# Rotary partner rows for the four A-head query and key tiles moved from PE permutation matmuls to SBUF-to-SBUF DMAs, with a ScalarE copy into PSUM

A Trainium2 kernel in raw Bass, reviewed for correctness before it was run.

## The reference

~~~python
import jax, jax.numpy as jnp
from jax import lax
import numpy as np
D_MODEL = 1024
BATCH = 1
SEQ = 256
DEPTH = 2
DEC_BATCH = 1
DEC_SEQ = 32
PAST_LEN = 512
CHUNK = 64
HEAD_DIM = 64
A_HEADS = 4
IDX_HEADS = 8
IDX_DIM = 32
TOPK_MAX = 256
B_GROUPS = 4
B_CHUNK = 128
C_HEADS = 4
D_HEADS = 4
BRANCH_WIDTH = 4 * HEAD_DIM
N_BRANCH = 4
D_FF = 2816
CONV_W = 3
Q_BLOCK = 128
ROPE_THETA = 10000.0
EPS = 1e-6
F_BIAS_INIT = 2.0
IN_SIZES = (A_HEADS * HEAD_DIM, A_HEADS * HEAD_DIM, A_HEADS * HEAD_DIM,
            IDX_HEADS * IDX_DIM, IDX_DIM, IDX_HEADS,
            B_GROUPS * HEAD_DIM, B_GROUPS * HEAD_DIM,
            C_HEADS * HEAD_DIM, C_HEADS * HEAD_DIM, C_HEADS * HEAD_DIM, C_HEADS,
            D_HEADS * HEAD_DIM, D_HEADS * HEAD_DIM, D_HEADS * HEAD_DIM)
IN_COLS = sum(IN_SIZES)
kernel_name = 'hybrid_streaming_encoder_step'
def rms_norm(x, g):
    xf = x.astype(jnp.float32)
    y = xf * lax.rsqrt(jnp.mean(xf * xf, axis=-1, keepdims=True) + EPS)
    return (y * g.astype(jnp.float32)).astype(x.dtype)
def layer_norm(x, g, b):
    xf = x.astype(jnp.float32)
    xc = xf - jnp.mean(xf, axis=-1, keepdims=True)
    var = jnp.mean(xc * xc, axis=-1, keepdims=True)
    return (xc * lax.rsqrt(var + EPS) * g.astype(jnp.float32) + b.astype(jnp.float32)).astype(x.dtype)
def rope(x, pos):
    half = x.shape[-1] // 2
    inv = ROPE_THETA ** (-jnp.arange(half, dtype=jnp.float32) / half)
    ang = pos.astype(jnp.float32)[:, None] * inv[None, :]
    cos = jnp.cos(ang)[:, None, :]
    sin = jnp.sin(ang)[:, None, :]
    xf = x.astype(jnp.float32)
    x1, x2 = xf[..., :half], xf[..., half:]
    return jnp.concatenate([x1 * cos - x2 * sin, x2 * cos + x1 * sin], axis=-1).astype(x.dtype)
def split_cols(p):
    offsets = np.cumsum(np.array(IN_SIZES))[:-1]
    return jnp.split(p, [int(o) for o in offsets], axis=-1)
def to_blocks(a, block):
    b, t = a.shape[:2]
    return jnp.swapaxes(a.reshape(b, t // block, block, *a.shape[2:]), 0, 1)
def from_blocks(a):
    nb, b, blk = a.shape[:3]
    return jnp.swapaxes(a, 0, 1).reshape(b, nb * blk, *a.shape[3:])
def dsa_attend(q, qi, wi, q_pos, k, v, ki, n_sel):
    n_keys = k.shape[1]
    limit = (q_pos // CHUNK + 1) * CHUNK
    dots = jnp.einsum('bqhd,bsd->bqhs', qi.astype(jnp.float32), ki.astype(jnp.float32)) * IDX_DIM ** -0.5
    score = jnp.einsum('bqh,bqhs->bqs', wi.astype(jnp.float32) * IDX_HEADS ** -0.5, jax.nn.relu(dots))
    admissible = jnp.arange(n_keys)[None, :] < limit[:, None]
    score = jnp.where(admissible[None], score, -jnp.inf)
    _, idx = lax.top_k(score, n_sel)
    valid = idx < limit[None, :, None]
    gather = jax.vmap(lambda rows, ids: rows[ids])
    k_sel = gather(k, idx)
    v_sel = gather(v, idx)
    logits = jnp.einsum('bqhd,bqkhd->bhqk', q, k_sel).astype(jnp.float32) * HEAD_DIM ** -0.5
    logits = jnp.where(valid[:, None], logits, -jnp.inf)
    p = jax.nn.softmax(logits, axis=-1).astype(v.dtype)
    return jnp.einsum('bhqk,bqkhd->bqhd', p, v_sel)
def fox_attend(q, f_q, q_pos, k, v, f_k):
    n_keys = k.shape[1]
    s = jnp.einsum('bqhd,bshd->bhqs', q, k).astype(jnp.float32) * HEAD_DIM ** -0.5
    s = s + jnp.moveaxis(f_q, 2, 1)[..., None] - jnp.moveaxis(f_k, 2, 1)[:, :, None, :]
    causal = jnp.arange(n_keys)[None, :] <= q_pos[:, None]
    s = jnp.where(causal, s, -jnp.inf)
    p = jax.nn.softmax(s, axis=-1).astype(v.dtype)
    return jnp.einsum('bhqs,bshd->bqhd', p, v)
def sb_attend(q, q_pos, k, v):
    n_keys = k.shape[1]
    z = jnp.einsum('bqhd,bshd->bhqs', q, k).astype(jnp.float32) * HEAD_DIM ** -0.5
    strict = jnp.arange(n_keys)[None, :] < q_pos[:, None]
    log_keep = jnp.where(strict, jax.nn.log_sigmoid(-z), 0.0)
    later = lax.cumsum(log_keep, axis=3, reverse=True) - log_keep
    weight = jnp.where(strict, jnp.exp(jax.nn.log_sigmoid(z) + later), 0.0)
    return jnp.einsum('bhqs,bshd->bqhd', weight.astype(v.dtype), v)
def spatial_gate(u, v, w_s, b_s):
    n = v.shape[2]
    tri = jnp.tril(jnp.ones((n, n), dtype=bool))
    w = jnp.where(tri[None], w_s[:, :n, :n], 0).astype(v.dtype)
    bias = jnp.swapaxes(b_s[:, :n], 0, 1)[None, None, :, :, None].astype(v.dtype)
    return u * (jnp.einsum('gts,bnsgc->bntgc', w, v) + bias)
def token_mixers(h, w_in, f_bias, lnv_g, lnv_b, w_s, b_s, w_branch, w_gate, b_gate, w_out, past):
    B, T, _ = h.shape
    (a_q, a_k, a_v, a_qi, a_ki, a_w, b_u, b_v,
     c_q, c_k, c_v, c_f, d_q, d_k, d_v) = split_cols(h @ w_in)
    heads = lambda t: t.reshape(B, T, -1, HEAD_DIM)
    past_len = 0 if past is None else past[0].shape[1]
    pos = past_len + jnp.arange(T)
    q_a, k_a, v_a = rope(heads(a_q), pos), rope(heads(a_k), pos), heads(a_v)
    qi = rope(a_qi.reshape(B, T, IDX_HEADS, IDX_DIM), pos)
    ki = rope(a_ki[:, :, None, :], pos)[:, :, 0, :]
    u = jax.nn.gelu(b_u)
    v_b = layer_norm(jax.nn.gelu(b_v), lnv_g, lnv_b)
    n = min(T, B_CHUNK)
    o_b = spatial_gate(u.reshape(B, T // n, n, B_GROUPS, HEAD_DIM),
                       v_b.reshape(B, T // n, n, B_GROUPS, HEAD_DIM), w_s, b_s).reshape(B, T, BRANCH_WIDTH)
    q_c, k_c, v_c = heads(c_q), heads(c_k), heads(c_v)
    logf = jax.nn.log_sigmoid(c_f.astype(jnp.float32) + f_bias.astype(jnp.float32))
    q_d, k_d, v_d = heads(d_q), heads(d_k), heads(d_v)
    if past is None:
        n_sel = min(TOPK_MAX, T // 4)
        o_a = from_blocks(lax.map(
            lambda blk: dsa_attend(blk[0], blk[1], blk[2], blk[3], k_a, v_a, ki, n_sel),
            (to_blocks(q_a, CHUNK), to_blocks(qi, CHUNK), to_blocks(a_w, CHUNK), pos.reshape(-1, CHUNK))))
        f_all = lax.cumsum(logf, axis=1)
        o_c = from_blocks(lax.map(
            lambda blk: fox_attend(blk[0], blk[1], blk[2], k_c, v_c, f_all),
            (to_blocks(q_c, Q_BLOCK), to_blocks(f_all, Q_BLOCK), pos.reshape(-1, Q_BLOCK))))
        o_d = from_blocks(lax.map(
            lambda blk: sb_attend(blk[0], blk[1], k_d, v_d),
            (to_blocks(q_d, Q_BLOCK), pos.reshape(-1, Q_BLOCK))))
    else:
        (pk_a, pv_a, pki, pk_c, pv_c, plogf, pk_d, pv_d) = past
        cat = lambda old, new: jnp.concatenate([old, new], axis=1)
        n_sel = min(TOPK_MAX, (past_len + T) // 4)
        o_a = dsa_attend(q_a, qi, a_w, pos, cat(pk_a, k_a), cat(pv_a, v_a), cat(pki, ki), n_sel)
        f_all = lax.cumsum(cat(plogf.astype(jnp.float32), logf), axis=1)
        o_c = fox_attend(q_c, f_all[:, past_len:], pos, cat(pk_c, k_c), cat(pv_c, v_c), f_all)
        o_d = sb_attend(q_d, pos, cat(pk_d, k_d), cat(pv_d, v_d))
    branches = (o_a.reshape(B, T, -1), o_b, o_c.reshape(B, T, -1), o_d.reshape(B, T, -1))
    gates = jax.nn.sigmoid((h @ w_gate + b_gate).astype(jnp.float32)).astype(h.dtype)
    gates = gates.reshape(B, T, N_BRANCH, D_MODEL)
    merged = gates[:, :, 0] * (branches[0] @ w_branch[0])
    for i in range(1, N_BRANCH):
        merged = merged + gates[:, :, i] * (branches[i] @ w_branch[i])
    return merged @ w_out, (k_a, v_a, ki, v_b, k_c, v_c, logf, k_d, v_d)
def conv_ffn(h, w_up, w_conv, b_conv, w_down, prefix):
    T = h.shape[1]
    up = h @ w_up
    ext = jnp.concatenate([prefix.astype(up.dtype), up], axis=1)
    conv = ext[:, 0:T] * w_conv[0]
    for j in range(1, CONV_W):
        conv = conv + ext[:, j:j + T] * w_conv[j]
    conv = conv + b_conv
    gate, val = jnp.split(conv, 2, axis=-1)
    return (jax.nn.silu(gate) * val) @ w_down, ext[:, T:]
def trunk_layer(x, c, params, past, conv_prefix):
    (g1, g2, w_mod, b_mod, w_in, f_bias, lnv_g, lnv_b, w_s, b_s,
     w_branch, w_gate, b_gate, w_out, w_up, w_conv, b_conv, w_down) = params
    mod = jax.nn.silu(c) @ w_mod + b_mod
    shift1, scale1, gate1, shift2, scale2, gate2 = [m[:, None, :] for m in jnp.split(mod, 6, axis=-1)]
    h = rms_norm(x, g1) * (1 + scale1) + shift1
    y, rows = token_mixers(h, w_in, f_bias, lnv_g, lnv_b, w_s, b_s, w_branch, w_gate, b_gate, w_out, past)
    x = x + gate1 * y
    h = rms_norm(x, g2) * (1 + scale2) + shift2
    f, conv_state = conv_ffn(h, w_up, w_conv, b_conv, w_down, conv_prefix)
    x = x + gate2 * f
    return x, rows + (conv_state,)
def setup_inputs(seed: int = 0) -> dict:
    key = jax.random.key(seed)
    ks = iter(jax.random.split(key, 40))
    nrm = lambda shape, scale=1.0: scale * jax.random.normal(next(ks), shape, jnp.float32)
    kv = lambda h: (DEPTH, DEC_BATCH, PAST_LEN, h, HEAD_DIM)
    return {
        'x_prompt': nrm((BATCH, SEQ, D_MODEL)),
        'x_sample': nrm((DEC_BATCH, DEC_SEQ, D_MODEL)),
        'cache_a_k': nrm(kv(A_HEADS)),
        'cache_a_v': nrm(kv(A_HEADS)),
        'cache_a_kidx': nrm((DEPTH, DEC_BATCH, PAST_LEN, IDX_DIM)),
        'cache_c_k': nrm(kv(C_HEADS)),
        'cache_c_v': nrm(kv(C_HEADS)),
        'cache_c_logf': jax.nn.log_sigmoid(nrm((DEPTH, DEC_BATCH, PAST_LEN, C_HEADS)) + F_BIAS_INIT),
        'cache_d_k': nrm(kv(D_HEADS)),
        'cache_d_v': nrm(kv(D_HEADS)),
        'state_ffn_conv': nrm((DEPTH, DEC_BATCH, CONV_W - 1, 2 * D_FF)),
        'c_prompt': nrm((BATCH, D_MODEL)),
        'c_sample': nrm((DEC_BATCH, D_MODEL)),
        'norm1_g': 1.0 + nrm((DEPTH, D_MODEL), 0.05),
        'norm2_g': 1.0 + nrm((DEPTH, D_MODEL), 0.05),
        'w_mod': nrm((DEPTH, D_MODEL, 6 * D_MODEL), 0.5 * D_MODEL ** -0.5),
        'b_mod': nrm((DEPTH, 6 * D_MODEL), 0.02),
        'w_in': nrm((DEPTH, D_MODEL, IN_COLS), D_MODEL ** -0.5),
        'f_bias': F_BIAS_INIT + nrm((DEPTH, C_HEADS), 0.5),
        'lnv_g': 1.0 + nrm((DEPTH, BRANCH_WIDTH), 0.05),
        'lnv_b': nrm((DEPTH, BRANCH_WIDTH), 0.02),
        'w_spatial': nrm((DEPTH, B_GROUPS, B_CHUNK, B_CHUNK), B_CHUNK ** -0.5),
        'b_spatial': 1.0 + nrm((DEPTH, B_GROUPS, B_CHUNK), 0.1),
        'w_branch': nrm((DEPTH, N_BRANCH, BRANCH_WIDTH, D_MODEL), BRANCH_WIDTH ** -0.5),
        'w_gate': nrm((DEPTH, D_MODEL, N_BRANCH * D_MODEL), D_MODEL ** -0.5),
        'b_gate': nrm((DEPTH, N_BRANCH * D_MODEL), 0.02),
        'w_out': nrm((DEPTH, D_MODEL, D_MODEL), D_MODEL ** -0.5),
        'w_up': nrm((DEPTH, D_MODEL, 2 * D_FF), D_MODEL ** -0.5),
        'w_conv': nrm((DEPTH, CONV_W, 2 * D_FF), CONV_W ** -0.5),
        'b_conv': nrm((DEPTH, 2 * D_FF), 0.02),
        'w_down': nrm((DEPTH, D_FF, D_MODEL), D_FF ** -0.5),
        'final_g': 1.0 + nrm((D_MODEL,), 0.05),
    }
def reference(x_prompt, x_sample, cache_a_k, cache_a_v, cache_a_kidx, cache_c_k, cache_c_v, cache_c_logf,
              cache_d_k, cache_d_v, state_ffn_conv, c_prompt, c_sample, norm1_g, norm2_g, w_mod, b_mod, w_in,
              f_bias, lnv_g, lnv_b, w_spatial, b_spatial, w_branch, w_gate, b_gate, w_out, w_up, w_conv, b_conv,
              w_down, final_g):
    prefix = jnp.zeros((x_prompt.shape[0], CONV_W - 1, w_up.shape[-1]), x_prompt.dtype)
    xp, xs = x_prompt, x_sample
    rows_p, rows_s = [], []
    for l in range(DEPTH):
        params = (norm1_g[l], norm2_g[l], w_mod[l], b_mod[l], w_in[l], f_bias[l], lnv_g[l], lnv_b[l],
                  w_spatial[l], b_spatial[l], w_branch[l], w_gate[l], b_gate[l], w_out[l], w_up[l],
                  w_conv[l], b_conv[l], w_down[l])
        past = (cache_a_k[l], cache_a_v[l], cache_a_kidx[l], cache_c_k[l], cache_c_v[l], cache_c_logf[l],
                cache_d_k[l], cache_d_v[l])
        xp, new_p = trunk_layer(xp, c_prompt, params, None, prefix)
        xs, new_s = trunk_layer(xs, c_sample, params, past, state_ffn_conv[l])
        rows_p.append(new_p)
        rows_s.append(new_s)
    def stacked(rows, i):
        return jnp.stack([r[i] for r in rows], axis=0)
    y_prompt = rms_norm(xp, final_g)
    y_sample = rms_norm(xs, final_g)
    return (y_prompt, y_sample,
            stacked(rows_p, 0), stacked(rows_s, 0),
            stacked(rows_p, 1), stacked(rows_s, 1),
            stacked(rows_p, 2), stacked(rows_s, 2),
            stacked(rows_s, 3),
            stacked(rows_p, 4), stacked(rows_s, 4),
            stacked(rows_p, 5), stacked(rows_s, 5),
            stacked(rows_p, 6), stacked(rows_s, 6),
            stacked(rows_p, 7), stacked(rows_s, 7),
            stacked(rows_p, 8), stacked(rows_s, 8),
            stacked(rows_p, 9), stacked(rows_s, 9))
_drawn_inputs = setup_inputs
def setup_inputs(seed=0):
    import zlib
    import numpy as np
    out = dict(_drawn_inputs(seed))
    spreads = {}
    factors = {'cache_c_logf': 35.159,
     'cache_d_k': 3.746,
     'lnv_b': 2.939,
     'b_spatial': 3.341,
     'b_gate': 8.0,
     'b_conv': 6.968,
     'cache_c_k': 2.951}
    for name, (base, spread) in spreads.items():
        noise = np.random.default_rng([zlib.crc32(name.encode()), seed]).standard_normal(out[name].shape)
        drawn = base * np.exp(spread * noise) if base else spread * noise
        out[name] = __import__('jax').numpy.asarray(drawn.astype(out[name].dtype))
    for name, factor in factors.items():
        out[name] = (out[name] * factor).astype(out[name].dtype)
    return out
~~~

## The kernel before

This version passed the check below.

Parts that the change does not touch are left out, as marked.

~~~python
from contextlib import ExitStack
import concourse.bass as bass
from concourse import mybir
F32 = mybir.dt.float32
F32R = mybir.dt.float32r
ALU = mybir.AluOpType
ACT = mybir.ActivationFunctionType
X = mybir.AxisListType.X
P = 128
DM = 1024
DEPTH = 2
TP, TS = 256, 32
T = TP + TS
PAST = 512
HD = 64
NH = 4
IH = 8
IDX = 32
FF = 2816
KT = DM // P
FT = FF // P
SEL_P = (TP // 4) // 8
SEL_S = ((PAST + TS) // 4) // 8
EPS = 1e-6
MASKED = -1e30
INADMISSIBLE = -1e38
TAKEN = -3e38
AQI, AKI, MISC, BU, BV, DQ, DK, DV, AQ, AK, AV, CQ, CK, CV = 0, 2, 3, 4, 6, 8, 10, 12, 14, 16, 18, 20, 22, 24
NIN = 26
ROPED = (AKI, AQI, AQI + 1, AQ, AQ + 1, AK, AK + 1)
ROPED_EARLY = 3
SWAP_AT = {4: (0, 1, 2), 17: (3,), 18: (4,), 20: (5,), 21: (6,)}
SWAP_BANK = (4, 3, 5, 4, 4, 4, 4)
DOT_BANKS = (2, 3, 4, 6)
MOD_BANK = 5
FROW, WROW = 0, 32
F_AT, W_AT = 64, 96
PIECE = 1024
NMOD = 48
MOD_A = 16
MOD_A_PAIRS, MOD_PAIRS = MOD_A // 2, NMOD // 2
MOD_B_PAIRS = MOD_PAIRS - MOD_A_PAIRS
MOD_BLOCKS = NMOD // 4
Q_IN, Q_GATE, Q_BRANCH, Q_OUT, Q_UP = 0, 26, 58, 66, 74
Q_DOWN = Q_UP + 2 * FT
S_OUT, S_UP, S_DOWN = Q_OUT - 1, Q_UP - 1, Q_DOWN - 1
DOWN_SPLIT = (8, 7, 7)
BR_BANKS = (2, 3, 4, 6, 7)
IN_CHUNKS = ((0, 1), (1, 3), (3, 5), (5, 7), (7, 8), (8, 8))
UP_CHUNKS = ((0, 2), (2, 5), (5, 8))
BRANCHES = (1, 3, 2, 0)
NB = len(BRANCHES)
LATE = KT * (NB - 2) + 5
TILES = [("in", t) for t in range(NIN) if t != AKI]
for _b in range(NB):
    for _m in range(KT):
        TILES.append(("gate", _b, _m))
        if _b == NB - 1 and _m >= 4:
            TILES += [("branch", _g // KT, _g % KT) for _g in range(LATE - 1 + 3 * (_m - 4), LATE - 1 + 3 * (_m - 3))]
        elif _b:
            TILES.append(("branch", _b - 1, _m))
def late(tile):
# ... lines 63 to 67 left out
OUT_TILE = TURN0[-1]
DOWN_TILE = OUT_TILE + KT
GB = 9
LAST_GROUPS = {0: 2, 2: 5, 5: 8}
MERGED_AT = (2, 3, 6, 7, 4, 5, 0, 1)
def slot_of(tile):
    return tile[1] if tile[0] == "in" else NIN + KT * tile[1] + tile[2]
def in_no(t):
    return TILES.index(("in", t))
def gate_no(g):
# ... lines 78 to 97 left out
DIRECT = (5, 6, 7, *range(13, 18), *range(23, 32))
BULK = {31: (0, 5), 39: (8, 13), 49: (18, 23)}
TURNED = ((0, 1, 2, 3), (0, 1, 4, 5), (2, 3, 6, 7), (0, 1, 2, 3))
def mod_step(n):
    return 8 + 2 * n + (n >= MOD_B_PAIRS)
NSPLIT = Q_DOWN + KT * 3
NPIECE = NMOD + NSPLIT
NSTEP = NSPLIT - 1
RING = 4
AHEAD = 3
NI, NU = 6, 4
C_ID, C_ONE = 0, P
C_EPS = 2 * P
C_QS = C_EPS + 8
EARLY_CONST = C_QS + 32
C_PA, C_PI, C_ADM, C_CAUSAL, C_STRICT, C_STRICT1, C_SPAT, C_NTRI, C_NONE, C_REP = (EARLY_CONST + P * i for i in range(10))
C_COSA = C_REP + P
C_SINA, C_COSI, C_SINI = C_COSA + T, C_COSA + 2 * T, C_COSA + 3 * T
C_NEW = C_COSA + 4 * T
C_FR = C_NEW + TS
C_FL = C_FR + 2
C_HALF = C_FL + 2 * NH
NCONST = C_HALF + 2
V_LG, V_LB = 0, 2
V_GATE = 4
V_CONV = V_GATE + 32
V_CB = V_CONV + 3 * 2 * FT
V_ST = V_CB + 2 * FT
V_FB = V_ST + 4 * FT
V_BS = V_FB + 1
NVEC = V_BS + 2 * P
M_MOD, M_G1, M_G2, NMV = 0, NMOD, NMOD + KT, NMOD + 2 * KT
N_PROJ_STORES = 10
CC = T + 2
GAP = 2 + TP
UPB, SILB, PRODB = 0, 4, 6
def encoder(nc, x_fm, mod_first, mod_vecs, c_fm, stream, vecs, consts, final_g, keys_t, vals, kidx_t, logf_past, w_sp_t,
            y_fm, o_proj, o_ki, o_vb, o_logf, o_conv):
    with ExitStack() as ctx:
# ... lines 137 to 214 left out
        ctx.enter_context(nc.sbuf_tensor("fence", [P, top[0] - base + 64], mybir.dt.uint8))
        ps = ctx.enter_context(nc.psum_tensor("ps", [P, 8, 512], F32))
        flat = ps[:].rearrange("p b n -> p (b n)")
        def sem(name):
            return ctx.enter_context(nc.semaphore(name))
# ... lines 220 to 241 left out
        mod_read = signal("mod_read", MOD_PAIRS)
        hi_ready = signal("hi_ready", NSTEP)
        lo_ready = signal("lo_ready", NSTEP)
        piece_done = signal("piece_done", NSTEP + 24)
        rows_taken = signal("rows_taken", 2)
        rows_turned = signal("rows_turned", 2)
        mod_ready = signal("mod_ready", 2)
        squared = signal("squared", 2 * KT)
        squares_added = signal("squares_added", 2 * KT)
        sums_ready = signal("sums_ready", 2)
        rstd_guess = signal("rstd_guess", 2)
        x_scaled = signal("x_scaled", 2 * KT)
        h_scaled = signal("h_scaled", 2 * KT)
        hh_ready = signal("hh_ready", 2 * KT)
        hl_ready = signal("hl_ready", 2 * KT)
        uh_ready = signal("uh_ready", 2 * KT)
        ul_ready = signal("ul_ready", 2 * KT)
        in_scaled = signal("in_scaled", NI)
        up_scaled = signal("up_scaled", NU)
        up_shifted = signal("up_shifted", NU)
        swapped = signal("swapped", 7)
        roped = signal("roped", 7)
        w_turned = signal("w_turned", 1)
        ki_turned = signal("ki_turned", 1)
        ki_spread = signal("ki_spread", 1)
        f_moved = signal("f_moved", 1)
        w_read = signal("w_read", 1)
        gelued = signal("gelued", 1)
        mean_ready = signal("mean_ready", 1)
        centred = signal("centred", 1)
        centred_squared = signal("centred_squared", 1)
        var_ready = signal("var_ready", 1)
        b_guess = signal("b_guess", 1)
        vb_ready = signal("vb_ready", 1)
        vb_turned = signal("vb_turned", 1)
        vb_tok = signal("vb_tok", 1)
        spatial_masked = signal("spatial_masked", 1)
        spatial_ready = signal("spatial_ready", 1)
        b_gated = signal("b_gated", 2)
        v_turned = signal("v_turned", 3)
        v_tok = signal("v_tok", 3)
        z_masked = signal("z_masked", 3)
        z_log = signal("z_log", 3)
# ... lines 285 to 326 left out
        def upto(l, signal, k=None):
            n = per_layer[signal.name]
            return l * n + ((n if k is None else k) + start_at.get(signal.name, 0))
        def taken(l, tiles):
            return l * TILES2 + (tiles + 1)
        def slot_for(l, piece):
# ... lines 333 to 351 left out
        D_ROWS, C_ROWS, A_ROWS = range(3)
# ... lines 353 to 364 left out
        def _(sp):
# ... lines 366 to 375 left out
            for l in range(DEPTH):
                def load_piece(q):
# ... lines 378 to 380 left out
                    for tile, a, e, c in parts_of(q):
                        o = raw[:, slot, c * P:(c + e - a) * P]
                        if tile[0] == "half":
                            halves = lambda ap: ap.rearrange("p (k h n) -> p k h n", k=KT, h=2)
                            sp.dma_start(halves(raw[:, slot, :])[:, :, c, :],
                                         halves(stream[l, tile[1]])[:, :, 0, :]).then_inc(raw_loaded[slot], 16)
                        elif tile[0] == "branch":
                            w = stream[l, NMOD + NIN + 4 * KT + 2 * BRANCHES[tile[1]] + tile[2] // 4]
                            n = tile[2] % 4 * P
                            sp.dma_start(o.rearrange("p (k n) -> p k n", n=P),
                                         w.rearrange("p (k n) -> p k n", k=2)[:, a:e, n:n + P]).then_inc(raw_loaded[slot], 16)
                        else:
                            w = stream[l, tile[1] if tile[0] == "piece" else NMOD + NIN + KT * BRANCHES[tile[1]] + tile[2]]
                            sp.dma_start(o, w[:, a * P:e * P]).then_inc(raw_loaded[slot], 16)
                for q in range(RING + RING * l):
                    load_piece(q)
                if l == 0:
                    sp.dma_start(cst[:, EARLY_CONST:], consts[:, EARLY_CONST:]).then_inc(consts_loaded, 16)
                    sp.dma_start(fg[:], final_g).then_inc(consts_loaded, 16)
                sp.wait_ge(bank_free[0], taken(l, 0))
                sp.wait_ge(bank_free[1], taken(l, 0))
                sp.wait_ge(mod_ready, upto(l, mod_ready, 0))
                sp.dma_start(vec[:], vecs[l]).then_inc(vecs_loaded, 16)
                sp.dma_start(wsp[:], w_sp_t[l]).then_inc(vecs_loaded, 16)
                sp.dma_start(lfp[:], logf_past[l]).then_inc(vecs_loaded, 16)
                def out_rounds():
                    with sp.Fori(0, (NSTEP - S_OUT) // 4) as r:
                        for q in (S_OUT, S_OUT + 2):
                            sp.wait_ge(lo_ready, upto(l, lo_ready, r * 4 + (q - 2)))
                            for j in range(2):
                                slot = slot_for(l, q + j)
                                sp.dma_start(raw[:, slot, :], rounds[l, r * 2 + (NMOD + q + 1) // 2, j]).then_inc(raw_loaded[slot], 16)
                def load_mod(n):
                    sp.wait_ge(mod_read, upto(l, mod_read, n))
                    sp.dma_start(mraw[:], rounds[l, NIN // 2 + n].rearrange("s p n -> p s n")).then_inc(mod_loaded, 32)
                after = {piece_at(mod_step(n)) + 6: n + 1 for n in range(mod_pairs(l) - 1)}
                stores = dict(enumerate((AK, AV, CK, CV, DK, DV)))
                first_store = piece_at(33) + 6
                for q in range(RING, S_OUT):
                    if l == 0 or q >= 2 * RING:
                        load_piece(q)
                    if q == 5:
                        load_mod(0)
                    if q == 6:
                        sp.dma_start(kix[:], kidx_t[l]).then_inc(kix_loaded, 16)
                    if q == 7:
                        sp.dma_start(kvk[:], keys_t[l, 2]).then_inc(kv_d_loaded, 16)
                        sp.dma_start(kvv[:], vals[l, 2]).then_inc(kv_d_loaded, 16)
                    if q in after:
                        load_mod(after[q])
                    if q == piece_at(32) + 5:
                        sp.wait_ge(pv_done, upto(l, pv_done, 4))
                        sp.dma_start(kvk[:], keys_t[l, 1]).then_inc(kv_c_loaded, 16)
                        sp.dma_start(kvv[:], vals[l, 1]).then_inc(kv_c_loaded, 16)
                    if q == piece_at(41) + 5:
                        sp.wait_ge(pv_done, upto(l, pv_done, 8))
                        sp.dma_start(kvk[:], keys_t[l, 0]).then_inc(kv_a_loaded, 16)
                        sp.dma_start(kvv[:], vals[l, 0]).then_inc(kv_a_loaded, 16)
                    if q == first_store:
                        sp.wait_ge(roped, upto(l, roped))
                        sp.wait_ge(ki_spread, upto(l, ki_spread))
                        sp.wait_ge(f_ready, upto(l, f_ready))
                        sp.sem_inc(settled, 1)
                        sp.wait_ge(vb_ready, upto(l, vb_ready))
                        sp.dma_start(o_ki[l], proj[0:IDX, AKI, :]).then_inc(proj_stored, 16)
                        sp.dma_start(o_vb[l, 0], proj[:, BV, TP:T]).then_inc(proj_stored, 16)
                        sp.dma_start(o_vb[l, 1], proj[:, BV + 1, TP:T]).then_inc(proj_stored, 16)
                        sp.dma_start(o_logf[l], lf[0:NH, :]).then_inc(proj_stored, 16)
                    if 0 <= q - first_store < 6:
                        t = stores[q - first_store]
                        sp.dma_start(o_proj[l, q - first_store], proj[:, t:t + 2, :]).then_inc(proj_stored, 16)
                out_rounds()
# ... lines 453 to 500 left out
        def _(pe):
# ... lines 502 to 538 left out
            for l in range(DEPTH):
# ... lines 540 to 583 left out
                    return last
                def mixer_tile(n, out, terms, ready=None):
                    for i, (high, low) in enumerate(terms):
                        q, c = divmod(CHUNK0[n] + i, KT)
                        if i == 0 or c == 0:
                            pe.wait_ge(lo_ready, upto(l, lo_ready, q + 1))
                        if ready is not None:
                            pe.wait_ge(ready, upto(l, ready, i + 1))
                        slot, w = slot_for(l, q), slice(c * P, (c + 1) * P)
                        mm(out, whi[:, slot, w], high, start=(i == 0), stop=False)
                        mm(out, whi[:, slot, w], low, start=False, stop=False)
                        last = mm(out, wlo[:, slot, w], high, start=False, stop=(i == len(terms) - 1))
                    last.then_inc(piece_done, 1)
                pe.wait_ge(mod_ready, upto(l, mod_ready, 0))
                pe.sem_inc(settled, 1)
                def swap(n):
                    t = ROPED[n]
                    if l + n == 0:
                        pe.wait_ge(consts_loaded, 16 * 2)
                    i = in_no(MISC if t == AKI else t)
                    pe.wait_ge(bank_free[i % 2], taken(l, i // 2 + 1))
                    if n == 3:
                        pe.wait_ge(vb_tok, upto(l, vb_tok))
                    elif n > 3:
                        pe.wait_ge(roped, upto(l, roped, n))
                        if n == 5:
                            pe.wait_ge(v_tok, upto(l, v_tok, 1))
                    perm = C_PI if n < ROPED_EARLY else C_PA
                    if t == AKI:
                        mm(ps[0:IDX, SWAP_BANK[n], 0:T], cst[0:IDX, perm:perm + IDX], proj[0:IDX, MISC, :], start=True,
                           stop=True).then_inc(swapped, 1)
                        return
                    mm(ps[:, SWAP_BANK[n], 0:T], cst[:, perm:perm + P], proj[:, t, :], start=True, stop=True).then_inc(swapped, 1)
                def index_dots(n):
                    c, h = n // IH, n % IH
                    j, r = h // 4, 32 * (h % 4)
                    if n == 0:
                        pe.wait_ge(ki_spread, upto(l, ki_spread))
                        pe.wait_ge(roped, upto(l, roped, ROPED_EARLY))
                    elif n >= 4:
                        pe.wait_ge(scored, upto(l, scored, n - 3))
                    mm(ps[:, DOT_BANKS[n % 4], 0:(c + 1) * P], proj[r:r + 32, AQI + j, c * P:(c + 1) * P],
                       proj[r:r + 32, AKI, 0:(c + 1) * P], start=True, stop=True).then_inc(dots, 1)
                def sample_dots(j):
                    if j == 0:
                        pe.wait_ge(scored, upto(l, scored, 2 * IH))
                        pe.wait_ge(kix_loaded, upto(l, kix_loaded))
                    else:
                        pe.wait_ge(relued, upto(l, relued, 2 * IH + 1))
                    for r in range(0, P, TS):
                        mm(ps[r:r + TS, 2, :], proj[r:r + TS, AQI + j, TP:T], kix[r:r + TS, :], start=True, stop=True,
                           skip_group_check=True)
                    for r in range(0, P, TS):
                        i = mm(ps[r:r + TS, 3, 0:TS], proj[r:r + TS, AQI + j, TP:T], proj[r:r + TS, AKI, TP:T], start=True,
# ... lines 638 to 663 left out
                def b_spatial():
                    pe.wait_ge(vb_tok, upto(l, vb_tok))
                    pe.wait_ge(spatial_masked, upto(l, spatial_masked))
                    for c, (a, n) in enumerate(((0, P), (P, P), (TP, TS))):
# ... lines 668 to 725 left out
                def values(n, u):
                    pe.wait_ge(probs_tok, upto(l, probs_tok, 4 * n + u + 1))
                    if u == 0:
                        pe.wait_ge(ol_ready, upto(l, ol_ready, 2 + 2 * n))
                        pe.wait_ge(v_tok, upto(l, v_tok, 1 + n))
                    kw = dict(skip_group_check=True)
                    for j in (u - 1,) if u in (1, 2) else range(2):
# ... lines 733 to 751 left out
                def attend(n, k, q_t, k_t, v_t):
                    if k == 0:
                        pe.wait_ge(probs_tok, upto(l, probs_tok, 4 * n))
                        pe.wait_ge(roped, upto(l, roped))
                        pe.sem_inc(settled, 1)
                        turn_rows(v_t, 3, v_turned)
                    if k == 1:
                        pe.wait_ge(v_tok, upto(l, v_tok, 1 + n))
                        pe.wait_ge(f_ready, upto(l, f_ready))
                        prompt_logits(n, 0, q_t, k_t)
# ... lines 762 to 778 left out
                def branch_tile(q):
# ... lines 780 to 783 left out
                    if j < 0:
                        pe.wait_ge(bank_free[TURN0[q] % 2], taken(l, TURN0[q] // 2))
                    elif j == 0:
                        pe.wait_ge(ol_ready, upto(l, ol_ready))
                    elif j - len(BR_BANKS) >= 3:
                        pe.wait_ge(merged_l, upto(l, merged_l, j - len(BR_BANKS) - 2))
                    elif j >= len(BR_BANKS):
                        pe.wait_ge(late_added, upto(l, late_added, j - len(BR_BANKS) + 1))
                    mixer_tile(q, ps[:, branch_bank(q), 0:T],
                               [(oh[:, 2 * i + k, 0:T], ol[:, 2 * i + k, 0:T]) for k in range(2)])
                for q, tile in enumerate(TILES):
# ... lines 795 to 799 left out
                    if q < NI:
                        if l or q >= AHEAD:
                            pe.wait_ge(lo_ready, upto(l, lo_ready, q + 1))
                        else:
                            pe.wait_ge(hi_ready, upto(l, hi_ready, q + 1))
                        pe.wait_ge(bank_free[q % 2], taken(l, q // 2))
                        o = ps[:, q % 2, 0:CC]
                        if l == 0 and t == 0:
# ... lines 808 to 816 left out
                    else:
                        pe.wait_ge(bank_free[TURN0[q] % 2], taken(l, TURN0[q] // 2))
                        mixer_tile(q, ps[:, TURN0[q] % 2, 0:T], [(hh[:, k, 0:T], hl[:, k, 0:T]) for k in range(KT)],
                                   hl_ready if q == NI else None)
# ... lines 821 to 824 left out
                    if t == 6:
                        pe.wait_ge(roped, upto(l, roped, 1))
                        mm(ps[:, 4, 0:T], cst[0:IDX, C_REP:C_REP + P], proj[0:IDX, AKI, :], start=True, stop=True).then_inc(ki_turned, 1)
                    if t == 7:
                        pe.wait_ge(bank_free[in_no(MISC) % 2], taken(l, in_no(MISC) // 2 + 1))
                        for b, (a, n) in enumerate(((0, P), (P, P), (TP, TS))):
                            i = mm(ps[0:n, 7, 8 * b:8 * b + IH], proj[W_AT:W_AT + IH, MISC, a:a + n],
# ... lines 832 to 853 left out
                    if t == 19:
                        pe.wait_ge(scored, upto(l, scored))
                        pe.wait_ge(bank_free[0], taken(l, NIN // 2 - 5))
                        pe.wait_ge(bank_free[1], taken(l, NIN // 2 - 5))
                        pe.sem_inc(settled, 1)
                        pe.wait_ge(roped, upto(l, roped, 5))
                        turn_rows(DV, 3, v_turned)
                    if t == 20:
                        pe.wait_ge(v_tok, upto(l, v_tok, 1))
                        prompt_logits(D_ROWS, 0, DQ, DK)
                    if t == 22:
                        pe.wait_ge(roped, upto(l, roped))
                        turn_probs(D_ROWS, 0)
                        prompt_logits(D_ROWS, 1, DQ, DK)
# ... lines 868 to 892 left out
                for m in range(KT):
                    t = OUT_TILE + m
                    pe.wait_ge(lo_ready, upto(l, lo_ready, S_OUT + m + 1))
                    pe.wait_ge(bank_free[t % 2], taken(l, t // 2))
                    product(ps[:, t % 2, 0:T], slot_for(l, S_OUT + m), (1, 0, True, True), merged_terms,
                            merged_l if m == 0 else None).then_inc(piece_done, 1)
# ... lines 899 to 949 left out
                for m in range(KT):
                    k0 = 0
                    t = DOWN_TILE + m
                    pe.wait_ge(bank_free[t % 2], taken(l, t // 2))
                    for c in range(3):
                        n = 3 * m + c
# ... lines 956 to 966 left out
        def _(act):
            A = nc.scalar.activation
# ... lines 969 to 988 left out
            for l in range(DEPTH):
# ... lines 990 to 993 left out
                def high(q):
# ... lines 995 to 998 left out
                    else:
                        act.wait_ge(piece_done, upto(l, piece_done, 0))
                    A(whi[:, slot, :], raw[:, slot, :], ACT.Copy).then_inc(hi_ready, 1)
                def high_in_loop(r, q, k, step):
                    slot = slot_for(l, q)
                    act.wait_ge(raw_loaded[slot], loaded(l, q, r * (16 * step // RING)))
                    act.wait_ge(piece_done, upto(l, piece_done, r * step + k))
                    A(whi[:, slot, :], raw[:, slot, :], ACT.Copy).then_inc(hi_ready, 1)
                def split_pieces(a, b):
                    for q in range(a, b):
# ... lines 1009 to 1013 left out
                def square(m, tile):
                    act.wait_ge(bank_free[tile % 2], taken(l, tile // 2 + 1))
                    A(work[:, m, :] if m else ps[:, 7, 0:T], x[:, m, :], ACT.Square).then_inc(squared, 1)
                def u_high(n, m):
# ... lines 1018 to 1025 left out
                def norm_high(n, a, b):
                    h, src, w = (hh, work, T) if n == 1 else (oh, hup, CC)
                    for k in range(a, b):
                        act.wait_ge(h_scaled, upto(l, h_scaled, (n - 1) * KT + k + 1))
                        A(h[:, k, 0:w], src[:, k, :], ACT.Copy).then_inc(hh_ready, 1)
                def take_scaled(q):
                    t = TILES[q][1]
                    act.wait_ge(in_scaled, upto(l, in_scaled, q + 1))
                    for g, (a, b, c) in enumerate(((0, TP, 0), (TP, T, TP + 2))):
                        i = A(proj[:, t, a:b], ps[:, q % 2, c:c + b - a], ACT.Identity, scale=cst[:, C_QS + t:C_QS + t + 1],
                              bias=shifts[:, q, g:g + 1])
                    i.then_inc(bank_free[q % 2], 1)
                if l == 0:
                    high(0)
                    act.wait_ge(mod_ready, upto(0, mod_ready, 0))
                    A(oh[:, :, TP:TP + 2], mod[:, 0:KT, :], ACT.Copy).then_inc(first_gap, 1)
                    for q in range(1, AHEAD + 1):
                        high(q)
                else:
                    high(AHEAD)
                    root(1)
                    high(AHEAD + 1)
                for t in range(NI):
                    take_scaled(t)
                    if t + 1 + min(l, 1) < NI:
                        high(AHEAD + t + 1 + min(l, 1))
                    norm_high(1, *IN_CHUNKS[t])
                def take_proj(q, t, bank):
                    act.wait_ge(piece_done, upto(l, piece_done, q + 1))
                    A(proj[:, t, :], ps[:, bank, 0:T], ACT.Copy, scale=cst[:, C_QS + t:C_QS + t + 1]).then_inc(bank_free[bank], 1)
                def take_gate(q, b, m):
                    g, t = KT * b + m, TURN0[q]
                    act.wait_ge(piece_done, upto(l, piece_done, q + 1))
                    if g - GB >= KT:
                        act.wait_ge(weighted, upto(l, weighted, g - GB - KT + 1))
                    elif g >= GB:
                        n = TURN0[branch_no(g - GB)]
                        act.wait_ge(bank_free[n % 2], taken(l, n // 2 + 1))
                    v = V_GATE + KT * BRANCHES[b] + m
                    A(gb[:, g % GB, :], ps[:, t % 2, 0:T], ACT.Sigmoid if g in DIRECT else ACT.Identity,
                      bias=vec[:, v:v + 1]).then_inc(bank_free[t % 2], 1)
                def sigmoid(a, b):
                    for g in (b - 2, b - 1):
                        n = TURN0[gate_no(g)]
                        act.wait_ge(bank_free[n % 2], taken(l, n // 2 + 1))
                    for s, e in ((a, min(b, a // GB * GB + GB)), (a // GB * GB + GB, b)):
                        if s < e:
                            o = gb[:, s % GB:s % GB + e - s, :]
                            A(o, o, ACT.Sigmoid).then_inc(sigmoided, 1)
                def rows_out(sample_bank, taken_out):
                    A(vt[:, 0:2, :], ps[:, 4, :].rearrange("p (c n) -> p c n", c=2), ACT.Copy)
                    A(vt[0:TS, 2, :], ps[0:TS, sample_bank, 0:256], ACT.Copy).then_inc(taken_out, 1)
                def soft_log(out, in_, logged):
                    in_order(A(out, in_, ACT.Abs))
# ... lines 1080 to 1096 left out
                def take_out(j, t):
                    A(oh[:, t, 0:T], ps[:, 6 + j, 0:T], ACT.Copy).then_inc(oh_ready, 1)
                def exps(n, c):
                    u = 3 * (n - 1) + c
# ... lines 1101 to 1123 left out
                def attend(n, k, q_t):
                    if k == 1:
# ... lines 1126 to 1128 left out
                        if n == A_ROWS:
                            act.wait_ge(roped, upto(l, roped))
                        spread_queries(q_t)
                    if k == 2:
# ... lines 1133 to 1140 left out
                        probs_out(n, 2)
                    if k == 9:
                        probs_out(n, 3)
                    if k == 10:
                        act.wait_ge(pv_done, upto(l, pv_done, 4 * n + 4))
                        for j in range(2):
                            take_out(j, out_tile(n) + j)
                def merged_high(m):
                    act.wait_ge(merged, upto(l, merged, m + 1))
                    A(oh[:, MERGED_AT[m], 0:T], ps[:, branch_bank(branch_no(KT * (NB - 1) + m)), 0:T], ACT.Copy).then_inc(merged_h, 1)
                for q, tile in enumerate(TILES):
                    if q >= NI:
                        for p in split_at(q):
                            high(p)
                    if tile[0] == "branch":
                        if tile[1] == NB - 1 and tile[2] + 1 in LAST_GROUPS.values():
                            group = {e: a for a, e in LAST_GROUPS.items()}[tile[2] + 1]
                            for m in range(group, tile[2] + 1):
                                merged_high(m)
                        continue
                    t = slot_of(tile)
                    if 9 <= t < 13:
                        for n in range(4 * (t - 9), 4 * (t - 8)):
                            relu(n)
                    if t in (13, 15):
                        relu(2 * IH + (t - 13) // 2)
                    if t == 8:
                        for i in range(2):
                            act.wait_ge(bank_free[i], taken(l, (in_no(BV + 2) + 1 - i) // 2))
                        A(proj[:, BU:BU + 4, :], proj[:, BU:BU + 4, :], ACT.Gelu_apprx_tanh).then_inc(gelued, 1)
                        exp_and_log()
                    if t == 12:
                        act.wait_ge(centred, upto(l, centred))
                        A(scr[:], proj[:, BV:BV + 2, :], ACT.Square).then_inc(centred_squared, 1)
                    if t == 13:
                        act.wait_ge(var_ready, upto(l, var_ready))
                        in_order(A(rstd[:], ps[:, 7, 0:T], ACT.Ln, scale=1.0 / 256, bias=eps))
                        A(rstd[:], rstd[:], ACT.Exp, scale=-0.5).then_inc(b_guess, 1)
                    if t == 14:
                        fx = fl8[0:8, 0, :]
                        act.wait_ge(vecs_loaded, upto(l, vecs_loaded))
                        act.wait_ge(f_moved, upto(l, f_moved))
                        in_order(A(fx, fl8[0:8, 1, :], ACT.Abs, bias=vec[0:8, V_FB:V_FB + 1]))
                        in_order(A(fx, fx, ACT.Exp, scale=-1.0))
                        A(fx, fx, ACT.Ln, bias=1.0).then_inc(f_log, 1)
                    if t == 17:
                        act.wait_ge(vb_turned, upto(l, vb_turned))
                        rows_out(7, vb_tok)
                    if t == 20:
                        for j in range(2):
# ... lines 1191 to 1256 left out
                def up_tile(p, odd, g, r):
# ... lines 1258 to 1268 left out
                    ends = ps[:, bank:bank + 1, TP:TP + 68].rearrange("p o (s c) -> p o s c", s=2)[:, :, :, 0:2]
                    A(tail[:, at(g * FT)], ends, ACT.Copy).then_inc(tap_ready, 1)
                    if r is not None:
                        q = S_UP + 2 * odd + 4 + g + RING
# ... lines 1273 to 1278 left out
                def product_high(p, odd):
                    act.wait_ge(product_ready, upto(l, product_ready, p + 1))
                    A(fah[:, bass.ds(p, 1), :] if not isinstance(p, int) else fah[:, p:p + 1, :],
                            ps[:, PRODB + odd:PRODB + odd + 1, 0:CC], ACT.Copy).then_inc(fah_ready, 1)
                act.wait_ge(proj_stored, upto(l, proj_stored))
                act.wait_ge(tail_stored, upto(l, tail_stored, 0))
# ... lines 1285 to 1323 left out
        def _(dve):
            V = nc.vector
# ... lines 1326 to 1393 left out
            for l in range(DEPTH):
# ... lines 1395 to 1436 left out
                def add_back(m, tile, gate_at, cols):
                    for g, ((a, b), c) in enumerate(zip(((0, TP), (TP, T)), cols)):
                        i = V.scalar_tensor_tensor(x[:, m, a:b], ps[:, tile % 2, c:c + b - a], mod[:, gate_at + m, g:g + 1],
                                                   x[:, m, a:b], ALU.mult, ALU.add)
                    i.then_inc(bank_free[tile % 2], 1)
                def u_low(n, m, tile):
                    dve.wait_ge(bank_free[tile % 2], taken(l, tile // 2 + 1))
                    if m:
                        dve.wait_ge(ul_ready, upto(l, ul_ready, (2 - n) * KT + m))
# ... lines 1446 to 1459 left out
                def rotate(n):
                    t, b = ROPED[n], SWAP_BANK[n]
                    cos, sin = (C_COSI, C_SINI) if n < ROPED_EARLY else (C_COSA, C_SINA)
                    dve.wait_ge(swapped, upto(l, swapped, n + 1))
                    if t == AKI:
                        k = slice(0, IDX)
                        V.tensor_tensor(ps[k, b, 0:T], ps[k, b, 0:T], cst[k, sin:sin + T], ALU.mult)
                        in_order(V.tensor_tensor(scr[k, n % 2, :], proj[k, MISC, :], cst[k, cos:cos + T], ALU.mult))
                        V.tensor_tensor(proj[k, AKI, :], ps[k, b, 0:T], scr[k, n % 2, :], ALU.add).then_inc(roped, 1)
                        return
                    V.tensor_tensor(ps[:, b, 0:T], ps[:, b, 0:T], cst[:, sin:sin + T], ALU.mult)
                    in_order(V.tensor_tensor(scr[:, n % 2, :], proj[:, t, :], cst[:, cos:cos + T], ALU.mult))
                    V.tensor_tensor(proj[:, t, :], ps[:, b, 0:T], scr[:, n % 2, :], ALU.add).then_inc(roped, 1)
                def spread_key():
                    dve.wait_ge(ki_turned, upto(l, ki_turned))
# ... lines 1475 to 1598 left out
                def weigh(b, m):
# ... lines 1600 to 1603 left out
                    if g in DIRECT:
                        gate = TURN0[gate_no(g)]
                        dve.wait_ge(bank_free[gate % 2], taken(l, gate // 2 + 1))
                    else:
                        dve.wait_ge(sigmoided, upto(l, sigmoided, (1, 3, 4)[b]))
                    if b == 0:
                        V.tensor_tensor(sums_m[:, m, :], y, gb[:, g % GB, :], ALU.mult).then_inc(bank_free[TURN0[n] % 2], 1)
                    else:
                        V.tensor_tensor(y, y, gb[:, g % GB, :], ALU.mult).then_inc(weighted, 1)
                def add_up(b, m):
                    n, before = branch_no(KT * b + m), branch_no(KT * (b - 1) + m)
# ... lines 1615 to 1618 left out
                    else:
                        dve.wait_ge(bank_free[TURN0[before] % 2], taken(l, TURN0[before] // 2 + 1))
                    if b == NB - 1:
                        V.tensor_tensor(y, y, sums_m[:, m, :], ALU.add).then_inc(merged, 1)
                    elif late(TILES[n]) >= 0:
                        V.tensor_tensor(sums_m[:, m, :], y, sums_m[:, m, :], ALU.add).then_inc(late_added, 1)
                    else:
                        V.tensor_tensor(sums_m[:, m, :], y, sums_m[:, m, :], ALU.add).then_inc(bank_free[TURN0[n] % 2], 1)
                def last_branch(a, e):
                    for m in range(a, e):
# ... lines 1629 to 1638 left out
                for tile in TILES:
# ... lines 1640 to 1655 left out
                    if t == 8:
                        dve.wait_ge(w_turned, upto(l, w_turned))
                        V.tensor_scalar(small[:, 16:32], ps[:, 7, 0:16], (IDX * IH) ** -0.5, None, ALU.mult)
                        V.tensor_scalar(small[0:TS, 32:40], ps[0:TS, 7, 16:24], (IDX * IH) ** -0.5, None, ALU.mult).then_inc(w_read, 1)
                        dve.wait_ge(w_read, upto(l, w_read))
                    if t == 7:
# ... lines 1662 to 1698 left out
                    if t == 12:
                        V.tensor_copy(fl8[0:8, 1, :], proj[F_AT:F_AT + 8, MISC, :]).then_inc(f_moved, 1)
                    if t == 15:
                        dve.wait_ge(f_moved, upto(l, f_moved))
# ... lines 1703 to 1784 left out
                for b in range(2):
                    dve.wait_ge(bank_free[b], taken(l, DOWN_TILE // 2))
                V.memset(ps[:, 0:2, 0:2], 0.0).then_inc(pads_ready, 1)
                dve.wait_ge(rstd_guess, upto(l, rstd_guess, 2))
# ... lines 1789 to 1863 left out
CONV_LINKS = 4
_OUTS = [("y_fm", (P, KT, T)), ("o_proj", (DEPTH, 6, P, 2, T)), ("o_ki", (DEPTH, IDX, T)), ("o_vb", (DEPTH, 2, P, TS)),
# ... lines 1866 to 1964 left out
def kernel(**inputs):
# ... lines 1966 to 1970 left out
    args = [nc.dram_tensor(k, v.shape, mybir.dt.from_np(v.dtype), kind="ExternalInput").ap() for k, v in a.items()]
    args += [nc.dram_tensor(n, shape, F32, kind="ExternalOutput").ap() for n, shape in _OUTS]
# ... lines 1973 to 1985 left out
~~~

## The change

The change takes four fp32 permutation matmuls per layer off TensorE. For the A-head query and key tiles, SP swaps the 32-row halves of each 64-row head with four DMAs into slots 3 to 6 of `gb`, which are idle until the gates start. ScalarE then copies the swapped tile into PSUM bank 4 and signals `swapped`, so VectorE's `rotate` runs as before. The index tiles keep the matmul route at slot 4.

~~~diff
--- before.py
+++ after.py
@@ -28,9 +28,10 @@
 AQI, AKI, MISC, BU, BV, DQ, DK, DV, AQ, AK, AV, CQ, CK, CV = 0, 2, 3, 4, 6, 8, 10, 12, 14, 16, 18, 20, 22, 24
 NIN = 26
 ROPED = (AKI, AQI, AQI + 1, AQ, AQ + 1, AK, AK + 1)
 ROPED_EARLY = 3
-SWAP_AT = {4: (0, 1, 2), 17: (3,), 18: (4,), 20: (5,), 21: (6,)}
+SWAP_AT = {4: (0, 1, 2)}
+PARTNER_AT = {18: 3, 19: 4, 21: 5, 22: 6}
 SWAP_BANK = (4, 3, 5, 4, 4, 4, 4)
 DOT_BANKS = (2, 3, 4, 6)
 MOD_BANK = 5
 FROW, WROW = 0, 32
@@ -259,8 +260,9 @@
         in_scaled = signal("in_scaled", NI)
         up_scaled = signal("up_scaled", NU)
         up_shifted = signal("up_shifted", NU)
         swapped = signal("swapped", 7)
+        partners_loaded = signal("partners_loaded", 4 * 4 * 16)
         roped = signal("roped", 7)
         w_turned = signal("w_turned", 1)
         ki_turned = signal("ki_turned", 1)
         ki_spread = signal("ki_spread", 1)
@@ -409,8 +411,14 @@
                             sp.wait_ge(lo_ready, upto(l, lo_ready, r * 4 + (q - 2)))
                             for j in range(2):
                                 slot = slot_for(l, q + j)
                                 sp.dma_start(raw[:, slot, :], rounds[l, r * 2 + (NMOD + q + 1) // 2, j]).then_inc(raw_loaded[slot], 16)
+                def move_partners(n):
+                    t = ROPED[n]
+                    sp.wait_ge(bank_free[in_no(t) % 2], taken(l, in_no(t) // 2 + 1))
+                    for r in range(0, P, 64):
+                        for a, b in ((r, r + 32), (r + 32, r)):
+                            sp.dma_start(gb[a:a + 32, n, :], proj[b:b + 32, t, :]).then_inc(partners_loaded, 16)
                 def load_mod(n):
                     sp.wait_ge(mod_read, upto(l, mod_read, n))
                     sp.dma_start(mraw[:], rounds[l, NIN // 2 + n].rearrange("s p n -> p s n")).then_inc(mod_loaded, 32)
                 after = {piece_at(mod_step(n)) + 6: n + 1 for n in range(mod_pairs(l) - 1)}
@@ -427,8 +435,11 @@
                         sp.dma_start(kvk[:], keys_t[l, 2]).then_inc(kv_d_loaded, 16)
                         sp.dma_start(kvv[:], vals[l, 2]).then_inc(kv_d_loaded, 16)
                     if q in after:
                         load_mod(after[q])
+                    for n in range(ROPED_EARLY, len(ROPED)):
+                        if q == in_no(ROPED[n]) + 8:
+                            move_partners(n)
                     if q == piece_at(32) + 5:
                         sp.wait_ge(pv_done, upto(l, pv_done, 4))
                         sp.dma_start(kvk[:], keys_t[l, 1]).then_inc(kv_c_loaded, 16)
                         sp.dma_start(kvv[:], vals[l, 1]).then_inc(kv_c_loaded, 16)
@@ -601,20 +612,13 @@
                     if l + n == 0:
                         pe.wait_ge(consts_loaded, 16 * 2)
                     i = in_no(MISC if t == AKI else t)
                     pe.wait_ge(bank_free[i % 2], taken(l, i // 2 + 1))
-                    if n == 3:
-                        pe.wait_ge(vb_tok, upto(l, vb_tok))
-                    elif n > 3:
-                        pe.wait_ge(roped, upto(l, roped, n))
-                        if n == 5:
-                            pe.wait_ge(v_tok, upto(l, v_tok, 1))
-                    perm = C_PI if n < ROPED_EARLY else C_PA
                     if t == AKI:
-                        mm(ps[0:IDX, SWAP_BANK[n], 0:T], cst[0:IDX, perm:perm + IDX], proj[0:IDX, MISC, :], start=True,
+                        mm(ps[0:IDX, SWAP_BANK[n], 0:T], cst[0:IDX, C_PI:C_PI + IDX], proj[0:IDX, MISC, :], start=True,
                            stop=True).then_inc(swapped, 1)
                         return
-                    mm(ps[:, SWAP_BANK[n], 0:T], cst[:, perm:perm + P], proj[:, t, :], start=True, stop=True).then_inc(swapped, 1)
+                    mm(ps[:, SWAP_BANK[n], 0:T], cst[:, C_PI:C_PI + P], proj[:, t, :], start=True, stop=True).then_inc(swapped, 1)
                 def index_dots(n):
                     c, h = n // IH, n % IH
                     j, r = h // 4, 32 * (h % 4)
                     if n == 0:
@@ -1052,8 +1056,13 @@
                     norm_high(1, *IN_CHUNKS[t])
                 def take_proj(q, t, bank):
                     act.wait_ge(piece_done, upto(l, piece_done, q + 1))
                     A(proj[:, t, :], ps[:, bank, 0:T], ACT.Copy, scale=cst[:, C_QS + t:C_QS + t + 1]).then_inc(bank_free[bank], 1)
+                def take_partner(n):
+                    act.wait_ge(partners_loaded, upto(l, partners_loaded, (n - ROPED_EARLY + 1) * 4 * 16))
+                    if n > ROPED_EARLY:
+                        act.wait_ge(roped, upto(l, roped, n))
+                    A(ps[:, SWAP_BANK[n], 0:T], gb[:, n, :], ACT.Copy).then_inc(swapped, 1)
                 def take_gate(q, b, m):
                     g, t = KT * b + m, TURN0[q]
                     act.wait_ge(piece_done, upto(l, piece_done, q + 1))
                     if g - GB >= KT:
@@ -1158,8 +1167,10 @@
                             for m in range(group, tile[2] + 1):
                                 merged_high(m)
                         continue
                     t = slot_of(tile)
+                    if t in PARTNER_AT:
+                        take_partner(PARTNER_AT[t])
                     if 9 <= t < 13:
                         for n in range(4 * (t - 9), 4 * (t - 8)):
                             relu(n)
                     if t in (13, 15):
~~~

## The check

The check is the build for the chip, then a run in the instruction-level simulator with its race detector on. The run must end, and the outputs must be finite and agree with the reference within bounds. The ways it can end:

A. it passes
B. a data race: two accesses to the same memory (SBUF, PSUM or DRAM) that nothing orders, a PSUM bank conflict among them
C. a semaphore race: a wait that different increments can meet, or an increment or clear that is not ordered with a wait and can change what the wait sees
D. deadlock or hang: instructions wait on each other for ever, whether the build finds the cycle, the simulator stops, or the run times out
E. NaN or inf turns up in an output or on the way
F. wrong values: finite, but they differ from the reference by more than the check allows
G. a read of memory that was never written or still holds another tile's data, or an access out of bounds
H. the build refuses the kernel: no space, an operand or instruction that the hardware rules do not allow, or a check of the builder such as low-precision accumulation
I. the chip stops the program with an error

## The review, before the run

**Layout and values.** HD is 64, so a rotary half is 32 rows. The pairs `(r, r + 32), (r + 32, r)` for r = 0 and 64 cover all 128 rows. The source is the scaled `proj`, as it was for the matmul. This matches the old route if `C_PA` is an unsigned swap and the sign lives in `C_SINA`. The name suggests that, but the table is not shown.

**`proj` tile.** ACT writes it, and SP waits `bank_free[in_no(t) % 2]` at `in_no(t) // 2 + 1`, the same test `swap` used. `rotate` overwrites it only after `swapped`, which follows the `partners_loaded` wait. That is safe if the wait really proves that all four DMAs have landed.

**`gb[:, 3..6]`.** Gates first write these slots at slot 26 and later, on ACT, after ACT's own reads. The previous layer's gate reads precede this layer's projections. Any aliasing of `gb` is in lines not shown.

**Bank 4.**
- n=3 follows `rows_out(7, vb_tok)` at ACT slot 17, but only in ACT order, which may not be enough.
- n=4 and n=6 wait `roped` for the preceding rotation.
- n=5 also needs ACT's read of the turned DV rows. PE turns them at slot 19 and wants `v_tok` at slot 20, so `rows_out` presumably sits at ACT slot 20, before the copy at 21.
- PE returns to the bank behind `roped` 5 at slot 19 and all of `roped` at slot 22. Both waits remain.

**`swapped`.** PE gives 3 and ACT gives 4, still 7 per layer. PE's three come at slot 4, far earlier than ACT's.

**Deadlock.**
- `in_no` of AQ, AQ+1, AK, AK+1 is 13, 14, 15, 16, so the moves are issued at SP q = 21, 22, 23, 24.
- q=23 first runs `load_mod(6)`, which needs the modulation pair of slot 18. That pair appears to be PE work and does not need ACT's slot-18 copy.
- q=21 likewise needs the slot-16 pair.
- Ring loads need low splits 17 to 20, which should run ahead of the rotations that depend on them.
- VectorE's rotate call sites are hidden. If they are driven by `SWAP_AT`, four rotations vanish and `roped` stops at 3.

**`partners_loaded`, the least trusted place.** Each move posts 4 × 16 = 64 on one semaphore. ACT waits at the intermediate totals 64, 128, 192 and 256: `(n - ROPED_EARLY + 1) * 4 * 16`. A threshold identifies its group only if the next group cannot be issued before the wait is met.

SP never waits for a group to land or to be read. Take n=5 and n=6:
- After issuing n=5 at q=23, SP reaches q=24.
- There it needs the ring slot of piece 20 and `bank_free[0]` for tile 16.
- ACT takes tile 16 at slot 17. Low split 20 belongs to about slot 18.
- Both normally precede `take_partner(5)` at ACT slot 21 and the rotation after it.

So n=6 may be in flight while ACT waits for 192. Three DMAs of n=5 plus one of n=6 also make 128 + 64 = 192, and one quarter of `gb[:, 5, :]` may then be missing.

The pair n=3 and n=4, at q=21 and 22, has the same shape. It is ordered only if rotation 3 comes before low split 20 on VectorE.

The Trainium skill, "DMA: Bandwidth & Descriptors", says that one queue does not give completion order and that DMAs in flight on a shared semaphore can fill each other's count. The rest of the kernel avoids this, with `raw_loaded[slot]` per ring slot and separate `kv_d`, `kv_c` and `kv_a` semaphores. One semaphore per partner tile, or a wait on the previous `swapped` before the next move, would close it.

**Build.** The copies are fp32 to fp32 on legal 32-row ranges. ScalarE writes four-byte words to PSUM. One semaphore is added.

Chances: A 25%, B 6%, C 48%, D 11%, E 1%, F 4%, G 2%, H 2%, I 1%.

Forecast: C.

## The result

The version failed with a semaphore race.

~~~text
SemaphoreRace: Activation (I-8198) waits for semaphore $150 partners_loaded >= 64, which can be met by SP (I-190) (incremented it to 16), SP (I-191) (incremented it to 32), SP (I-192) (incremented it to 48), SP (I-193) (incremented it to 64) and also by SP (I-197) (incremented it to 80), SP (I-198) (incremented it to 96), SP (I-199) (incremented it to 112), SP (I-200) (incremented it to 128): on hardware the wait may pass after either.
~~~

## The repair

A later version passed the same check. Against the failing version:

~~~diff
--- before.py
+++ after.py
@@ -255,19 +255,19 @@
         h_scaled = signal("h_scaled", 2 * KT)
         hh_ready = signal("hh_ready", 2 * KT)
         hl_ready = signal("hl_ready", 2 * KT)
         uh_ready = signal("uh_ready", 2 * KT)
         ul_ready = signal("ul_ready", 2 * KT)
         in_scaled = signal("in_scaled", NI)
         up_scaled = signal("up_scaled", NU)
         up_shifted = signal("up_shifted", NU)
         swapped = signal("swapped", 7)
-        partners_loaded = signal("partners_loaded", 4 * 4 * 16)
+        partner_loaded = [signal(f"partner_loaded{n}", 4 * 16) for n in range(ROPED_EARLY, len(ROPED))]
         roped = signal("roped", 7)
         w_turned = signal("w_turned", 1)
         ki_turned = signal("ki_turned", 1)
         ki_spread = signal("ki_spread", 1)
         f_moved = signal("f_moved", 1)
         w_read = signal("w_read", 1)
         gelued = signal("gelued", 1)
         mean_ready = signal("mean_ready", 1)
         centred = signal("centred", 1)
@@ -411,19 +411,19 @@
                             sp.wait_ge(lo_ready, upto(l, lo_ready, r * 4 + (q - 2)))
                             for j in range(2):
                                 slot = slot_for(l, q + j)
                                 sp.dma_start(raw[:, slot, :], rounds[l, r * 2 + (NMOD + q + 1) // 2, j]).then_inc(raw_loaded[slot], 16)
                 def move_partners(n):
                     t = ROPED[n]
                     sp.wait_ge(bank_free[in_no(t) % 2], taken(l, in_no(t) // 2 + 1))
                     for r in range(0, P, 64):
                         for a, b in ((r, r + 32), (r + 32, r)):
-                            sp.dma_start(gb[a:a + 32, n, :], proj[b:b + 32, t, :]).then_inc(partners_loaded, 16)
+                            sp.dma_start(gb[a:a + 32, n, :], proj[b:b + 32, t, :]).then_inc(partner_loaded[n - ROPED_EARLY], 16)
                 def load_mod(n):
                     sp.wait_ge(mod_read, upto(l, mod_read, n))
                     sp.dma_start(mraw[:], rounds[l, NIN // 2 + n].rearrange("s p n -> p s n")).then_inc(mod_loaded, 32)
                 after = {piece_at(mod_step(n)) + 6: n + 1 for n in range(mod_pairs(l) - 1)}
                 stores = dict(enumerate((AK, AV, CK, CV, DK, DV)))
                 first_store = piece_at(33) + 6
                 for q in range(RING, S_OUT):
                     if l == 0 or q >= 2 * RING:
                         load_piece(q)
@@ -1052,21 +1052,25 @@
                 for t in range(NI):
                     take_scaled(t)
                     if t + 1 + min(l, 1) < NI:
                         high(AHEAD + t + 1 + min(l, 1))
                     norm_high(1, *IN_CHUNKS[t])
                 def take_proj(q, t, bank):
                     act.wait_ge(piece_done, upto(l, piece_done, q + 1))
                     A(proj[:, t, :], ps[:, bank, 0:T], ACT.Copy, scale=cst[:, C_QS + t:C_QS + t + 1]).then_inc(bank_free[bank], 1)
                 def take_partner(n):
-                    act.wait_ge(partners_loaded, upto(l, partners_loaded, (n - ROPED_EARLY + 1) * 4 * 16))
-                    if n > ROPED_EARLY:
+                    act.wait_ge(partner_loaded[n - ROPED_EARLY], upto(l, partner_loaded[n - ROPED_EARLY]))
+                    if n == ROPED_EARLY:
+                        act.wait_ge(vb_tok, upto(l, vb_tok))
+                    else:
                         act.wait_ge(roped, upto(l, roped, n))
+                        if n == 5:
+                            act.wait_ge(v_tok, upto(l, v_tok, 1))
                     A(ps[:, SWAP_BANK[n], 0:T], gb[:, n, :], ACT.Copy).then_inc(swapped, 1)
                 def take_gate(q, b, m):
                     g, t = KT * b + m, TURN0[q]
                     act.wait_ge(piece_done, upto(l, piece_done, q + 1))
                     if g - GB >= KT:
                         act.wait_ge(weighted, upto(l, weighted, g - GB - KT + 1))
                     elif g >= GB:
                         n = TURN0[branch_no(g - GB)]
                         act.wait_ge(bank_free[n % 2], taken(l, n // 2 + 1))
~~~

## Why

**The fault.** All sixteen partner DMAs of a layer count on one semaphore, and ACT waits on it at intermediate totals:

- `sp.dma_start(gb[a:a + 32, n, :], proj[b:b + 32, t, :]).then_inc(partners_loaded, 16)`
- `act.wait_ge(partners_loaded, upto(l, partners_loaded, (n - ROPED_EARLY + 1) * 4 * 16))`

For n = 3 the total is (3 - 3 + 1) * 4 * 16 = 64. With 256 increments per layer, a wait of 64 belongs to layer 0. The message reports that wait: `partners_loaded >= 64`. SP I-190 to I-193, ending at 64, are therefore the four DMAs for n = 3. I-197 to I-200, ending at 128, are those for n = 4.

**How the groups overlap.** `in_no(AQ)` is 13 and `in_no(AQ + 1)` is 14, so SP issues the moves at q = 21 and q = 22. Inside `move_partners` the second move waits only that tile 14 has left its PSUM bank: `sp.wait_ge(bank_free[in_no(t) % 2], taken(l, in_no(t) // 2 + 1))`. That says nothing about whether the first group has landed or whether ACT has passed its wait.

Three SP instruction numbers lie between the groups. The report shows that nothing there orders the second group after I-8198.

Both groups can thus be in flight. Three DMAs of n = 3 and one of n = 4 make 48 + 16 = 64, as do other mixtures. ACT may then copy `gb[:, 3, :]` into PSUM while 32 of its rows are missing.

**The repair.** These lines remove the fault:

- the list `partner_loaded`, one semaphore per tile with 4 * 16 per layer;
- the increment `partner_loaded[n - ROPED_EARLY]`;
- the wait `upto(l, partner_loaded[n - ROPED_EARLY])`.

Only the four DMAs that fill `gb[:, n, :]` can now meet the wait, and all 64 increments are needed. This cures the fault, because the condition now means that this tile has landed.

The next layer's group on the same semaphore cannot mix in. At `first_store` SP runs `sp.wait_ge(roped, upto(l, roped))`. The last rotations follow `swapped`, and `swapped` follows ACT's partner waits.

**Lines that do not bear on the message.** The added waits on `vb_tok` and `v_tok` restore, on ACT, guards that the change had deleted from `swap`. They hold the write to bank 4 until earlier turned rows have been taken out. `rows_out` reads that bank as `ps[:, 4, :]`. They do not touch the semaphore count.

**Not settled.** Only one wait was reported, so it is open whether those for n = 4 and n = 5 race too. No run has the per-tile semaphores without the two extra waits, so the need for those waits is unknown. Whether any values were actually wrong in the failing run is not shown.

## On a chip

It could do harm on a chip: the wait may pass early, and ACT would copy stale rows of `gb` into the rotary sum, giving wrong queries or keys depending on timing. This rests on the Trainium skill, "DMA: Bandwidth & Descriptors", which reports partially landed data on trn2 when DMAs in flight share a semaphore; this kernel was not run on a chip.

## The review in hindsight

The review was right on letter and cause. The deciding step was "SP never waits for a group to land or to be read", followed by the sum of three DMAs of one group and one of the next. It also asked for one semaphore per partner tile, which is what the repair does.

The pair it put first is not the one reported. It worked out n = 5 and n = 6 with the threshold 192, and left n = 3 and n = 4 as "ordered only if rotation 3 comes before low split 20 on VectorE". The tool reported that second pair, at 64. That condition was wrongly stated: the low splits are on GpSimd, and the second move comes at q = 22, where the ring load did not order the pair, as the report shows.

Its bank 4 item left n = 3 with "in ACT order". The repair adds explicit waits there, but no run shows whether they were needed.

Its doubt about hidden rotation call sites did not come true: the repaired version leaves `SWAP_AT` and those sites unchanged and passes.

## What to carry to other kernels

When several groups of DMAs count on one semaphore and a consumer waits at an intermediate total, look for the line that stops the next group from being issued before that wait has passed. If there is none, and none that makes the issuing engine wait for the earlier group to land, later increments can stand in for missing earlier ones, even from the same issuing engine. Give each group in flight its own semaphore and wait for that group's full count. A wait that guards the DMA's source does not by itself order its completion against the previous group.
